# A change to a kernel

A Trainium2 kernel in raw Bass. Each change is traced through the code before it is run; then its result is given, and at the end why.

## The inputs

From the reference program:

~~~python
D_MODEL = 2048
BATCH = 1
SEQ = 256
DEPTH = 1
DEC_BATCH = 8
DEC_SEQ = 1
PAST_LEN = 2048
PAGE_SIZE = 128
D_MIX = D_MODEL
D_HGRN = D_MIX // 2
HGRN_DK = 128
HGRN_DV = 128
HGRN_HEADS = D_HGRN // HGRN_DV
D_FORGET = HGRN_HEADS * HGRN_DK
D_POOL = D_MIX - D_HGRN
POOL_WINDOWS = (2, 4, 8, 16)
N_POOL = len(POOL_WINDOWS)
D_PG = D_POOL // N_POOL
POOL_BUF = max(POOL_WINDOWS) - 1
D_IN = 2 * D_FORGET + 2 * D_HGRN + D_POOL
D_FF = -(-(8 * D_MODEL) // (3 * 256)) * 256
PLE_DIM = 256
CHUNK = 16
EPS = 1e-6
kernel_name = "hymba_hgrn2_multiscale_pool_decoder"
_drawn_inputs = setup_inputs
def setup_inputs(seed: int = 0) -> dict:
    key = jax.random.key(seed)
    ks = jax.random.split(key, 20)
    f32 = jnp.float32
    def nrm(k, shape, scale):
        return jax.random.normal(k, shape, f32) * scale
    def gain(k, shape):
        return 1.0 + 0.02 * jax.random.normal(k, shape, f32)
    return {
        'x_prompt': nrm(ks[0], (BATCH, SEQ, D_MODEL), 1.0),
        'x_sample': nrm(ks[1], (DEC_BATCH, DEC_SEQ, D_MODEL), 1.0),
        'state_hgrn': nrm(ks[2], (DEPTH, DEC_BATCH, HGRN_HEADS, HGRN_DK, HGRN_DV), 0.5),
        'state_pool': nrm(ks[3], (DEPTH, DEC_BATCH, POOL_BUF, D_POOL), 1.0),
        'p_prompt': nrm(ks[4], (DEPTH, BATCH, SEQ, PLE_DIM), 1.0),
        'p_sample': nrm(ks[5], (DEPTH, DEC_BATCH, DEC_SEQ, PLE_DIM), 1.0),
        'g_mix': gain(ks[6], (DEPTH, D_MODEL)),
        'w_in': nrm(ks[7], (DEPTH, D_MODEL, D_IN), D_MODEL ** -0.5),
        'lb_logits': nrm(ks[8], (DEPTH, D_FORGET), 0.5),
        'g_head': gain(ks[9], (DEPTH, HGRN_DV)),
        'w_pool': nrm(ks[10], (DEPTH, N_POOL, D_PG, D_PG), D_PG ** -0.5),
        'pool_scale': gain(ks[11], (DEPTH, D_POOL)),
        'w_out': nrm(ks[12], (DEPTH, D_MIX, D_MODEL), D_MIX ** -0.5),
        'g_ffn': gain(ks[13], (DEPTH, D_MODEL)),
        'w_gate_up': nrm(ks[14], (DEPTH, D_MODEL, 2 * D_FF), D_MODEL ** -0.5),
        'w_down': nrm(ks[15], (DEPTH, D_FF, D_MODEL), D_FF ** -0.5),
        'w_ple': nrm(ks[16], (DEPTH, PLE_DIM, D_MODEL), PLE_DIM ** -0.5),
        'g_ple': gain(ks[17], (DEPTH, D_MODEL)),
        'w_ple_gate': nrm(ks[18], (DEPTH, D_MODEL, D_MODEL), D_MODEL ** -0.5),
        'g_final': gain(ks[19], (D_MODEL,)),
    }
def setup_inputs(seed=0):
    import zlib
    import numpy as np
    out = dict(_drawn_inputs(seed))
    spreads = {}
    factors = {'g_head': 7.106, 'pool_scale': 5.444, 'g_ffn': 4.746, 'g_ple': 7.438, 'g_final': 2.91}
    for name, (base, spread) in spreads.items():
        noise = np.random.default_rng([zlib.crc32(name.encode()), seed]).standard_normal(out[name].shape)
        drawn = base * np.exp(spread * noise) if base else spread * noise
        out[name] = __import__('jax').numpy.asarray(drawn.astype(out[name].dtype))
    for name, factor in factors.items():
        out[name] = (out[name] * factor).astype(out[name].dtype)
    return out
~~~

## The kernel

This version passes the check below. Parts that the changes do not touch are left out, as marked.

~~~python
from contextlib import ExitStack
import numpy as np
import concourse.bass as bass
from concourse import mybir
ALU = mybir.AluOpType
ACT = mybir.ActivationFunctionType
F32 = mybir.dt.float32
F16 = mybir.dt.float16
U8 = mybir.dt.uint8
P = 128
D = 2048
KT = D // P
# ... lines 13 to 25 left out
LEVELS = 8
COLS = 512
BLOCK_KT = 2
TPG = COLS // P
# ... lines 30 to 43 left out
VEC_AT = {}
# ... lines 45 to 94 left out
for _ in range(OUT_GROUPS - 1):
    S_OUT_O.append(Stage(S_OUT_O[-1] if S_OUT_O else S_IN, 1, 4))
S_POOL = Stage(S_OUT_O[-1], 1, 2, closed=True)
S_OUT_O.append(Stage(S_POOL, 1, 4))
for _ in range(OUT_GROUPS):
    S_OUT_P.append(Stage(S_OUT_P[-1] if S_OUT_P else S_OUT_O[-1], 1, 4))
# ... lines 101 to 109 left out
IN_HALF = (0, 0, 0, 1, 1, 1, 0, 1, 0, 1)
IN_GATED = (0, 1, 3, 4, 6, 7)
# ... lines 112 to 180 left out
MASKS = P + 2 * (P - 2)
# ... lines 182 to 187 left out
def build(nc, io):
    with ExitStack() as ctx:
# ... lines 190 to 226 left out
        masks_f = big[:, 5 * D:5 * D + MASKS]
# ... lines 228 to 253 left out
        ident = sb("ident", [P, P])
        ones = sb("ones", [P, P])
        ident16 = sb("ident16", [P, P], F16)
        masks = sb("masks", [P, MASKS], U8)
# ... lines 258 to 295 left out
        id_in, c_in, v_in, p_in, buf_in = sem("id_in"), sem("c_in"), sem("v_in"), sem("p_in"), sem("buf_in")
# ... lines 297 to 301 left out
        x_blk_in, masks_ready, x_ready = sem("x_blk_in"), sem("masks_ready"), sem("x_ready")
# ... lines 303 to 329 left out
        w_in, w_out, w_ple, w_down, w_gate = (rows(io[n]) for n in ("w_in", "w_out", "w_ple", "w_down", "w_ple_gate"))
        w_gu = io["w_gate_up"].rearrange("o (k p) (s n) -> p (o k) s n", p=P, s=2)
        w_pool = io["w_pool"].rearrange("o g (k p) n -> p (o g) k n", p=P)
        block = ctx.enter_context(nc.Block())
        @block.sync
        def _(sp):
# ... lines 336 to 341 left out
                    dst = dst.rearrange("p (k s n) -> p k s n", k=BLOCK_KT, s=2)
                    for half in range(2):
                        sp.dma_start(dst[:, :, half, :], src[:, :, half, :]).then_inc(landed[s], 16)
                    return
                if len(src.shape) == 3:
                    dst = dst.rearrange("p (k n) -> p k n", k=src.shape[1])
                elif len(src.shape) == 4:
                    dst = dst.rearrange("p (g k n) -> p g k n", g=src.shape[1], k=src.shape[2])
                sp.dma_start(dst, src).then_inc(landed[s], 16)
            def std(w):
                return lambda i, j: w[:, 2 * j:2 * j + 2, bass.ds(i * COLS, COLS)]
            def one_tile(w):
                return lambda i, j: w[:, 8 * (j % 2):8 * (j % 2) + 8, (i * TPG + j // 2) * P:(i * TPG + j // 2 + 1) * P]
            def gate_up(i, j):
                return w_gu[:, 2 * j:2 * j + 2, :, bass.ds(i * 256, 256)]
            sp.dma_start(x_tok[:, 0, :], io["x_prompt"][0, 0:P, :]).then_inc(x_in[0], 16)
            sp.dma_start(x_tok[:, 1, :], io["x_prompt"][0, P:SEQ, :]).then_inc(x_in[1], 16)
            for i in range(S_IN.groups):
                for j in range(8):
                    load(S_IN, i, j, std(w_in)(IN_COLS[i], j), first=i == 0 and j < RAW_SLOTS)
            for i, st in enumerate(S_OUT_O):
                if i == OUT_GROUPS - 1:
                    for j in range(2):
                        load(S_POOL, 0, j, w_pool[:, 2 * j:2 * j + 2, :, :])
                for j in range(4):
                    load(st, 0, j, std(w_out)(i, j))
            for i, st in enumerate(S_OUT_P):
                for j in range(4):
                    load(st, 0, j, std(w_out)(i, 4 + j))
            for j in range(4):
                load(S_PLE, 0, j, w_ple[:, :, j * COLS:(j + 1) * COLS])
            with sp.Fori(0, S_FFN.groups) as i:
                for j in range(8):
                    load(S_FFN, i, j, gate_up(i, j))
            with sp.Fori(0, S_DOWN.groups) as i:
                for j in range(S_DOWN.bpg):
                    load(S_DOWN, i, j, std(w_down)(i, j))
            for j in range(8):
                load(S_GATE, 0, j, std(w_gate)(0, j))
            with sp.Fori(1, S_GATE.groups - 1) as i:
                for j in range(8):
                    load(S_GATE, i, j, std(w_gate)(i, j))
            for j in range(8):
                load(S_GATE, S_GATE.groups - 1, j, one_tile(w_gate)(S_GATE.groups - 1, j))
            for n, cols in enumerate((slice(0, Y_CUT), slice(Y_CUT, D))):
                sp.wait_ge(y_scaled_dve, n + 1)
                if n == 1:
                    sp.wait_ge(drained["dve"], drain_of("yp_3_0")[1])
                sp.dma_start(io["y_prompt"][0, 0:P, cols], y_tok[:, 0, cols]).then_inc(stored, 16)
            sp.wait_ge(y_scaled_dve, 3)
            sp.wait_ge(drained["act"], drain_of("yq_3")[1])
            sp.dma_start(io["y_sample"][:, 0, :].rearrange("b (c d) -> b c d", c=4), y_smp.rearrange("b (c d) -> b c d", c=4))\
                .then_inc(stored, 16)
            sp.wait_ge(stored, 16 * 5)
            sp.wait_ge(buf_stored, 16 * 3)
            sp.wait_ge(sf_out, 16 * QUADS)
            sp.wait_ge(state_out[0], 16 * PAIRS)
            sp.wait_ge(state_out[1], 16 * PAIRS)
        @block.gpsimd
        def _(pool):
            def load_state(h):
                pool.dma_start(state[:, h % 2, :, :], io["state_hgrn"][0, :, h, :, :].rearrange("b d v -> d b v"))\
                    .then_inc(state_in[h % 2], 16)
            for name, n in VEC_ROWS:
                at = VEC_AT[name][0]
                src = io[name].rearrange("a (k p) -> (a k) p", p=P) if name != "g_final" else \
# ... lines 408 to 414 stand in the diff
            pool.dma_start(ple_smp, io["p_sample"][0, :, 0, :]).then_inc(p_in, 16)
            pool.wait_ge(lo_done, 8)
            load_state(0)
            load_state(1)
            pool.wait_ge(drained["dve"], drain_of(f"n1_{KT - 1}")[1])
            pool.dma_start(buf_tok, io["state_pool"][0].rearrange("b j c -> (b j) c")).then_inc(buf_in, 16)
            pool.dma_start(io["new_pool_sample"][0, :, 0:POOL_BUF - 1, :], io["state_pool"][0, :, 1:POOL_BUF, :])\
                .then_inc(buf_stored, 16)
            nc.gpsimd.memset(scores[:, 0:2], 0.0)
            nc.gpsimd.memset(kv_wide[0], 0.0)
            for n in range(2):
                last = nc.gpsimd.memset(win[n][:, :, 0:WPAD], 0.0)
            last.then_inc(zero_ready, 1)
            pool.wait_ge(masks_ready, 1)
            def x_blocks(ns):
                for n in ns:
                    m, q = n // 4, n % 4
                    pool.wait_ge(lo_done, X_LOAD_AT + AHEAD + 2 * n // 3)
                    src = io["x_prompt"][0, 32 * m:32 * m + 32, :].rearrange("r (k q f) -> r k q f", q=4, f=32)
                    pool.dma_start(x_blk[32 * q:32 * q + 32, :, 32 * m:32 * m + 32], src[:, :, q, :]).then_inc(x_blk_in, 16)
            x_blocks(range(X_FIRST))
            for p in range(PAIRS):
                for h in (2 * p, 2 * p + 1):
                    pool.wait_ge(drained["dve"], drain_of(f"ou_{p}_3")[1])
                    pool.dma_start(io["new_hgrn_sample"][0, :, h, :, :].rearrange("b d v -> d b v"),
                                   state[:, h % 2, :, :]).then_inc(state_out[h % 2], 16)
                if p == 0:
                    x_blocks(range(X_FIRST, 4 * (SEQ // 32)))
                if p + 1 < PAIRS:
                    for h in (2 * p + 2, 2 * p + 3):
                        pool.wait_ge(s_lo_ready, h - 1)
                        pool.wait_ge(state_out[h % 2], 16 * (p + 1))
                        load_state(h)
                if p == 1:
                    pool.wait_ge(job_done, job_value("sb"))
                    nc.gpsimd.memset(kv_wide[1], 0.0).then_inc(zero_ready, 1)
            pool.wait_ge(drained["act"], drain_of("ut_1")[1])
            pool.dma_start(io["new_pool_prompt"][0, 0, :, :], u_last[0:POOL_BUF, :]).then_inc(buf_stored, 16)
            pool.dma_start(io["new_pool_sample"][0, :, POOL_BUF - 1, :], u_last[POOL_BUF:, :]).then_inc(buf_stored, 16)
            for k in range(1, KT, 2):
                pool.wait_ge(n_hi_ready, KT + k + 1)
                pool.wait_ge(xn_ready, X_SCALED + k + 1)
                nc.gpsimd.tensor_tensor(n_lo[:, k, :], ntmp(k), n_hi[:, k, :], ALU.subtract).then_inc(n_odd, 1)
        @block.scalar
        def _(act):
            def split(st, i, j):
                act.wait_ge(landed[st.raw_slot(j)], 16 * st.landed(i, j))
                b = st.block(i, j)
                if not (isinstance(b, int) and b < HL_SLOTS):
                    act.wait_ge(used, b - st.hl_before(i, j) + 1)
                nc.scalar.activation(hi[:, st.hl_slot(j), :], raw[:, st.raw_slot(j), :], ACT.Copy,
                                     scale=WSCALE).then_inc(hi_done, 1)
            def gates(st, i, ns, c, j=0, reuse=False):
                for n in ns:
                    if reuse:
                        act.wait_ge(acc_free, st.tile(i, n) - (TPG - 1))
                    wait_tile(act, st, i, n, j)
                    if st is S_IN and IN_KIND[i] == "f":
                        head, tail, smp = pieces(gate_t[:, n, :])
                        nc.scalar.activation(head, acc[:, n, 0:P], ACT.Sigmoid, scale=c)
                        nc.scalar.activation(backwards(tail), acc[:, n, P:SEQ], ACT.Sigmoid, scale=c)
                        nc.scalar.activation(smp, acc[:, n, SEQ:TOK], ACT.Sigmoid, scale=c).then_inc(gate_ready, 1)
                        continue
                    nc.scalar.activation(gate_t[:, n, :], acc[:, n, 0:TOK], ACT.Sigmoid, scale=c).then_inc(gate_ready, 1)
            def group(st, i, evac, nxt=None, between=None, done=AHEAD, late=0):
                for j in range(done, st.bpg):
# ... lines 481 to 494 left out
            act.dma_start(ident[:], io["c_ident"]).then_inc(id_in, 16)
            act.dma_start(x_smp, io["x_sample"][:, 0, :]).then_inc(x_in[2], 16)
# ... lines 497 to 545 left out
            def pack_keys(c, l):
                if l == 0:
                    act.wait_ge(acc_free, TPG * (3 * c + 2))
                    if c:
                        wait_job(f"lv_{c - 1}_{LEVELS - 2}")
# ... lines 551 to 559 left out
            def quad_part(c, r):
# ... lines 561 to 587 left out
                elif r == 22:
# ... lines 589 to 594 left out
                    act.dma_start(io["new_hgrn_prompt"][0, 0, 4 * c:4 * c + 4].rearrange("h d v -> d h v"), s_final[:])\
# ... lines 596 to 706 left out
            for n, cols in enumerate((slice(0, Y_CUT), slice(Y_CUT, Y_LATE))):
# ... lines 708 to 715 left out
                act.dma_start(io["y_prompt"][0, P:SEQ, cols], y_tok[:, 1, cols]).then_inc(stored, 16)
# ... lines 717 to 719 left out
        def _(dve):
            links = [0]
            stt, ts, tt = nc.vector.scalar_tensor_tensor, nc.vector.tensor_scalar, nc.vector.tensor_tensor
            def link(ins):
                if isinstance(ins, str):
                    dve.wait_ge(drained["dve"], drain_of(ins)[1])
                    return
                links[0] += 1
                ins.then_inc(chain, 1)
                dve.wait_ge(chain, links[0])
# ... lines 730 to 746 left out
            def newton(r, v, tmp):
                link(stt(tmp, r, -0.5, r, ALU.mult, ALU.mult))
                link(tt(tmp, tmp, v, ALU.mult))
                return stt(r, tmp, 1.5, r, ALU.add, ALU.mult)
            def token_rstd(name, n):
                ts(ss[:, 0:2], bank(name)[:, 0:2], 1.0 / D, EPS, ALU.mult, ALU.add)
                link(drain(ts(ss[0:NSAMP, 2:3], bank(name)[0:NSAMP, 2:3], 1.0 / D, EPS, ALU.mult, ALU.add), name))
# ... lines 754 to 756 left out
            def rstd_row(name, n):
                link(drain(ts(h_sq, bank(name)[:, 0:TOK], 1.0 / D, EPS, ALU.mult, ALU.add), name))
                nc.vector.reciprocal(rstd_bc, h_sq).then_inc(mean_ready, 1)
                dve.wait_ge(rstd_ready, n)
                return newton(rstd_bc, h_sq, tg32[:, 0, :])
            def drain(ins, name):
                ins.then_inc(drained["dve"], 1)
                return name
            def bank(name):
                return wrk[:, JOB[name] % JOB_BANKS, :]
            nc.vector.memset(idle16, 0.0).then_inc(idle_ready, 1)
            nc.vector.memset(ones[:], 1.0)
            nc.vector.memset(ss[:], 1.0)
            nc.vector.memset(ss10, 1.0).then_inc(const_ready, 1)
            dve.wait_ge(const_ready, 1)
            def half_squares(a):
                dve.wait_ge(x_in[a], 16)
                x = x_tok[:, a, HALF_D:]
                link(nc.vector.tensor_tensor_reduce(junk[:, HALF_D:], x, x, 1.0, 0.0, ALU.mult, ALU.add, sq_dve[:, a:a + 1]))
            half_squares(0)
            wait_job("xs")
            x_s = h_all[:, :, SEQ:TOK]
            link(drain(nc.vector.tensor_copy(x_s, bank("xs")[:, 0:KT * NSAMP].rearrange("p (k b) -> p k b", b=NSAMP)), "xs"))
            link(tt(xs_sq, x_s, x_s, ALU.mult))
            nc.vector.reduce_sum(xs_ssq, xs_sq.rearrange("p k b -> p b k"), axis=mybir.AxisListType.X).then_inc(xq_ready, 1)
            half_squares(1)
            wait_job("xq")
            drain(ts(ss10[:, 2:], bank("xq")[:, 0:NSAMP], 1.0 / D, EPS, ALU.mult, ALU.add), "xq")
            dve.wait_ge(sq_ready, 2)
            link(tt(ss10[:, 0:2], sq_act, sq_dve, ALU.add))
            link(ts(ss10[:, 0:2], ss10[:, 0:2], 1.0 / D, EPS, ALU.mult, ALU.add))
            dve.wait_ge(drained["dve"], drain_of("xq")[1])
            nc.vector.reciprocal(rs10, ss10).then_inc(mean_ready, 1)
            wait_job("vec")
            drain(nc.vector.tensor_copy(vec[:], bank("vec")[:, 0:NVEC]), "vec")
            dve.wait_ge(drained["dve"], drain_of("vec")[1])
            def v(name):
                at, n = VEC_AT[name]
                return vec[:, at:at + n]
            ts(gm8[:], v("g_mix"), NSCALE, None, ALU.mult).then_inc(const_ready, 1)
            dve.wait_ge(const_ready, 2)
            link(tt(xs_n, x_s, gm8[:].unsqueeze(2).to_broadcast([P, KT, NSAMP]), ALU.mult))
            dve.wait_ge(rstd_ready, 1)
            newton(rs10, ss10, nt10).then_inc(rs0_ready, 1)
            dve.wait_ge(rs0_ready, 1)
            def x_scaled(a, c):
                cols = slice(c * COLS, (c + 1) * COLS)
                ts(xn_tok[:, a, cols], x_tok[:, a, cols], rs10[:, a:a + 1], None, ALU.mult).then_inc(xn_ready, 1)
            def vectors():
                ts(gf8[:], v("g_ffn"), NSCALE, None, ALU.mult)
                ts(gh8[:], v("g_head"), NSCALE, None, ALU.mult)
                ts(ps8[:], v("pool_scale"), NSCALE * C_N, None, ALU.mult)
                tt(lbt[:, 0, :], v("lb_logits"), v("lb_logits"), ALU.subtract).then_inc(const_ready, 1)
            x_scaled(0, 0)
            tt(xs_n, xs_n, rs10[:, 2:].unsqueeze(1).to_broadcast([P, KT, NSAMP]), ALU.mult).then_inc(xs_ready, 1)
            split(S_IN, 0, 0)
            dve.wait_ge(ns_hi, 1)
            tt(n_lo[:, :, SEQ:TOK], xs_n, n_hi[:, :, SEQ:TOK], ALU.subtract).then_inc(ns_ready, 1)
            for k in range(KT):
                if k in EARLY_SPLITS:
                    split(S_IN, 0, EARLY_SPLITS.index(k) + 1)
                if k in (1, 3, 5):
                    x_scaled(0, k // 2 + 1)
                if k == VEC_K:
                    vectors()
                dve.wait_ge(n_hi_ready, k + 1)
                drain(stt(n_lo[:, k, 0:SEQ], bank(f"n1_{k}")[:, 0:SEQ], gm8[:, k:k + 1], n_hi[:, k, 0:SEQ],
# ... lines 824 to 832 stand in the diff
                link(ts(lbt[:, 3, :], lbt[:, 0, :], -1.0, 1.0, ALU.mult, ALU.add))
                link(ts(nomlb[:], lbt[:, 3, :], -1.0, None, ALU.mult))
            def ple_tokens():
                for k in range(2):
                    wait_job(f"pt_{k}")
                    link(ts(pt_hi[:, k, :], bank(f"pt_{k}")[:, 0:TOK], NSCALE, None, ALU.mult))
                    drain(stt(pt_lo[:, k, :], bank(f"pt_{k}")[:, 0:TOK], NSCALE, pt_hi[:, k, :],
                              ALU.mult, ALU.subtract), f"pt_{k}")
            def one(x, i, n=0):
                return x[:, bass.ds(i * TPG + n, 1)]
            def tile_of(x, i, n):
                return one(x, i, n).rearrange("p a t -> p (a t)")
            def evict_in(i):
                if i not in IN_GATED:
                    return
                gate0, at = IN_GATED.index(i) * TPG, TPG * IN_HALF[i]
                for n in range(TPG):
                    dve.wait_ge(gate_ready, gate0 + n + 1)
                    k = at + n
                    if IN_KIND[i] == "f":
                        ts(f_all[:, k, :], gate_t[:, n, :], lbt[:, 3, k:k + 1], lbt[:, 0, k:k + 1], ALU.mult, ALU.add)
                        ts(k_all[:, k, :], gate_t[:, n, :], nomlb[:, k:k + 1], lbt[:, 3, k:k + 1], ALU.mult, ALU.add)\
                            .then_inc(acc_free, 1)
                    elif IN_KIND[i] == "q":
                        head, tail, smp = pieces(q_all[:, k, :])
                        for dst, src, gate in zip((head, backwards(tail), smp), pieces(acc[:, n, :]), pieces(gate_t[:, n, :])):
                            last = stt(dst, src, C_N * QSCALE, gate, ALU.mult, ALU.mult)
                        last.then_inc(acc_free, 1)
                    else:
                        stt(sg_all[:, k, :], acc[:, n, 0:TOK], C_N, gate_t[:, n, :], ALU.mult, ALU.mult).then_inc(acc_free, 1)
            def halves(x, l):
                return x.rearrange("p h (n s k) -> p h n s k", s=2, k=1 << l)
            def level(c, l):
                hs, size = slice(4 * c, 4 * c + 4), 1 << l
                q, k, f = (halves(x[:, hs, 0:SEQ], l) for x in (q_all, k_all, f_all))
                wait_job(f"lv_{c}_{l}" if l < LEVELS - 1 else f"cr_{c}")
                dve.wait_ge(tot_ready, 7 * c + l)
                if l == LEVELS - 1:
                    shape = [P, 4, 1, size]
                    tt(k[:, :, :, 0], k[:, :, :, 0], f[:, :, :, 1, 0:1].to_broadcast(shape), ALU.mult).then_inc(lev_ready, 1)
                    return
                n = P // (2 * size)
                shape = [P, 4, n, size]
                for x, first in ((q, 1), (k, 0)):
                    for a in range(2):
                        at, own, other = slice(a * n, (a + 1) * n), first ^ a, 1 - (first ^ a)
                        last = tt(x[:, :, at, own], x[:, :, at, own], f[:, :, at, other, 0:1].to_broadcast(shape), ALU.mult)
                    last.then_inc(lev_ready, 1)
            def level_total(c, l):
                f = halves(f_all[:, 4 * c:4 * c + 4, 0:SEQ], l)
                dve.wait_ge(lev_ready, 16 * c + 2 * l + 3)
                tt(f[:, :, :, 0, 0], f[:, :, :, 0, 0], f[:, :, :, 1, 0], ALU.mult).then_inc(tot_ready, 1)
            def pair_states(p, bs):
                for h in range(2):
                    dve.wait_ge(state_in[h], 16 * (p + 1))
                for bb in bs:
                    name = f"ou_{p}_{bb}"
                    wait_job(name)
                    for n in range(4):
                        h, b = n // 2, 4 * (n % 2) + bb
                        s = state[:, h, b, :]
                        last = stt(s, s, f_all[:, 2 * p + h, SEQ + b:SEQ + b + 1], bank(name)[:, n * P:(n + 1) * P],
                                   ALU.mult, ALU.add)
                    drain(last, name)
            def sample_halves(c):
                hs, wide = slice(4 * c, 4 * c + 4), kv_wide[c]
# ... lines 899 to 901 left out
                link(ts(q16[:, hs, :, 0], q_s, Q_UP, None, ALU.mult))
# ... lines 903 to 906 left out
                link(nc.vector.tensor_copy(wide[1][:, :, :, 0:4:2], src[1]))
                tt(wide[0][:, :, :, 2:4], src[0], wide[0][:, :, :, 0:2], ALU.subtract)
                tt(wide[1][:, :, :, 1:4:2], src[1], wide[1][:, :, :, 0:4:2], ALU.subtract).then_inc(kv4_ready, 1)
            def take_diagonal(c):
# ... lines 911 to 914 left out
                for a in range(2):
                    wait_job(f"dg_{c}_{a}")
                    drain(nc.vector.copy_predicated(scores[:, a], masks[:, 0:P].unsqueeze(1).to_broadcast([P, 4, P]),
                                                    bank(f"dg_{c}_{a}").rearrange("p (h t) -> p h t", h=4)), f"dg_{c}_{a}")
            def take_scores(c, l):
# ... lines 920 to 922 left out
                if l == LEVELS - 2:
# ... lines 924 to 928 left out
                for a in range(2):
                    at = P + 2 * (P - (P >> l)) + a * n
                    mask = masks[:, at:at + n].unsqueeze(2)
# ... lines 932 to 950 left out
            def sample_rest(p, r):
# ... lines 952 to 957 left out
                elif r == 10:
# ... lines 959 to 961 left out
                    link(nc.vector.tensor_copy(o_smp[:, hs, :], parts[:, :, :, 1]))
                    drain(tt(o_smp[:, hs, :], o_smp[:, hs, :], parts[:, :, :, 0], ALU.add), f"os_{p}")
            def window(g):
# ... lines 965 to 970 left out
                link(tt(dst[:, :, WPAD + 1:], u[:, :, 1:SEQ], u[:, :, 0:SEQ - 1], ALU.add))
                m, n = 2, 1
                while m < w:
                    last, dst = dst, win[n % 2]
                    link(tt(dst[:, :, WPAD:], last[:, :, WPAD:], last[:, :, WPAD - m:WPAD - m + SEQ], ALU.add))
                    m, n = 2 * m, n + 1
                link(stt(dst[:, :, WPAD:WPAD + 16], dst[:, :, WPAD:WPAD + 16], float(w),
                         rcnt[:, g, :].unsqueeze(1).to_broadcast([P, 2, 16]), ALU.mult, ALU.mult))
                stt(u, dst[:, :, WPAD:], 1.0 / w, u, ALU.mult, ALU.subtract).then_inc(pool_ready, 1)
            def sample_windows():
                wait_job("ut_1")
                u_s = u_all[:, :, SEQ:TOK]
                link(tt(sb_sum[:], sb_sum[:], u_s, ALU.add))
# ... lines 984 to 1002 left out
            def sample_mix(c):
                hs = slice(4 * c, 4 * c + 4)
                link(stt(o_smp[:, hs], o_smp[:, hs], gh8[:, 0:1], sg_all[:, hs, SEQ:TOK], ALU.mult, ALU.mult))
                link(nc.vector.tensor_copy(m_hi[:, hs, SEQ:TOK], o_smp[:, hs]))
# ... lines 1007 to 1023 left out
            for b in range(MIX_END):
# ... lines 1025 to 1060 left out
                if b == RMS_AT:
                    dve.wait_ge(drained["act"], drain_of(f"o_{PAIRS - 1}")[1])
                    link(ts(ss_o[:], ss_o[:], 1.0 / P, EPS, ALU.mult, ALU.add))
                    nc.vector.reciprocal(rs_o[:], ss_o[:]).then_inc(mean_ready, 1)
                if b == ROOT_AT + 1:
                    dve.wait_ge(rstd_ready, 3)
                    link(newton(rs_o[:], ss_o[:], rt[:].rearrange("p (h a) -> p h a", a=2)))
# ... lines 1068 to 1070 left out
                if b == SAMPLE_ROOT_AT + 1:
                    dve.wait_ge(rstd_ready, 4)
                    link(newton(o_sq[:], o_ms[:], gate_t[:, 0, 0:HEADS * NSAMP].rearrange("p (h b) -> p h b", b=NSAMP)))
                    link(tt(o_smp[:], o_smp[:], o_sq[:], ALU.mult))
# ... lines 1075 to 1086 left out
                if b == OSS_AT:
                    wait_job("oss")
                    link(drain(ts(o_ms[:], bank("oss")[:, 0:64].rearrange("p (h b) -> p h b", b=NSAMP), 1.0 / P,
# ... lines 1090 to 1106 left out
            for a in range(2):
                ts(diag[:, a * P:(a + 1) * P], ident[:], rs[:, a:a + 1], None, ALU.mult)
            ts(diag_smp, ident[0:NSAMP, 0:NSAMP], rs[0:NSAMP, 2:3], None, ALU.mult).then_inc(diag_ready, 1)
# ... lines 1110 to 1193 left out
            at, n = VEC_AT["g_ple"]
            g_ple = vec[:, at:at + n]
# ... lines 1196 to 1228 left out
            link(drain(ts(ssp[0:NSAMP, 2:3], bank("ya")[0:NSAMP, 2:3], 1.0 / D, EPS, ALU.mult, ALU.add), "ya"))
# ... lines 1230 to 1232 left out
            link(drain(stt(ss[0:NSAMP, 2:3], bank("ys")[0:NSAMP, 2:3], 1.0 / D, ssp[0:NSAMP, 2:3], ALU.mult, ALU.add), "ys"))
# ... lines 1234 to 1243 left out
        def _(pe):
# ... lines 1245 to 1258 left out
            def stream(st, i, x_hi, x_lo, ready=None, layout=None, sigmoid_frees=False, woven=None):
                for j in range(st.bpg):
# ... lines 1261 to 1268 left out
                    for n in (j // 2,) if narrow else range(TPG):
# ... lines 1270 to 1278 left out
                        for kk in range(8 if narrow else BLOCK_KT):
                            at, kt = layout(j, n, kk) if layout else (kk * COLS + n * P, BLOCK_KT * j + kk)
                            if narrow:
                                at, kt = kk * P, 8 * (j % 2) + kk
                            wh = hi[:, st.hl_slot(j), at:at + P]
                            wl = lo[:, st.hl_slot(j), at:at + P]
# ... lines 1285 to 1317 left out
            for k in range(KT):
                last = nc.tensor.transpose(out[:, k * NSAMP:(k + 1) * NSAMP], x_smp[:, k * P:(k + 1) * P],
                                           ident[0:NSAMP, 0:NSAMP])
# ... lines 1321 to 1327 left out
            nc.tensor.transpose(job("vec")[:, 0:NVEC], vec_rows, ident[0:NVEC, 0:NVEC]).then_inc(job_done, 1)
# ... lines 1329 to 1333 left out
            def n_features(k):
# ... lines 1335 to 1338 left out
                nc.tensor.transpose(out[:, 0:P], xn_tok[:, 0, k * P:(k + 1) * P], ident[:])
                yield
                nc.tensor.transpose(out[:, P:SEQ], xn_tok[:, 1, k * P:(k + 1) * P], ident[:]).then_inc(job_done, 1)
# ... lines 1342 to 1355 left out
            def ple_features():
                pe.wait_ge(p_in, 32)
                outs = [job(f"pt_{k}") for k in range(2)]
                for k, out in enumerate(outs):
                    for a in range(2):
                        nc.tensor.transpose(out[:, a * P:(a + 1) * P], ple_tok[:, a, k * P:(k + 1) * P], ident[:])
                        yield
                for k, out in enumerate(outs):
                    nc.tensor.transpose(out[:, SEQ:TOK], ple_smp[:, k * P:(k + 1) * P], ident[0:NSAMP, 0:NSAMP])\
                        .then_inc(job_done, 1)
                yield
            def sample_kv(p):
                pe.wait_ge(kv4_ready, p // 2 + 1)
                out = job(f"kv_{p}").bitcast(F16)
                for n in range(8):
                    at = 16 * (p % 2) + 4 * (n % 4)
                    last = nc.tensor.transpose(out[:, n * P:(n + 1) * P],
                                               kv_wide[p // 2][:, n // 4, at:at + 4, :].rearrange("p c r -> p (c r)"),
# ... lines 1374 to 1377 left out
            def prompt_v(p):
                out = job(f"vt_{p}")
                for n in range(4):
                    last = nc.tensor.transpose(out[:, n * P:(n + 1) * P],
                                               v_all[:, 2 * p + n // 2, (n % 2) * P:(n % 2 + 1) * P], ident[:])
# ... lines 1383 to 1406 left out
            def level_scores(c, l):
# ... lines 1408 to 1411 left out
                for h in range(4):
                    q = q_all[:, 4 * c + h, 0:SEQ]
                    right = bass.AP(q.tensor, q.offset + size, [list(q.ap[0]), [P - size, 2], [2 * size, P >> (l + 1)], [1, size]])
                    last = mm(out[:, h * P:(h + 1) * P].rearrange("p (a n k) -> p a n k", a=2, k=size), k_pack[:, h, :], right,
# ... lines 1416 to 1428 left out
            def end_keys(p):
                out = job(f"ks_{p}")
                pe.wait_ge(lev_ready, 16 * (p // 2) + 16)
                for n in range(4):
                    last = nc.tensor.transpose(out[:, n * P:(n + 1) * P],
                                               k_all[:, 2 * p + n // 2, (n % 2) * P:(n % 2 + 1) * P], ident[:])
                    if n == 3:
                        last.then_inc(job_done, 1)
                    yield
            def pair_out(p):
                c = p // 2
                out = job(f"o_{p}")
                pe.wait_ge(drained["dve"], drain_of(f"lv_{c}_{LEVELS - 2}")[1])
                pe.wait_ge(drained["act"], drain_of(f"cr_{c}")[1])
                for h in range(2):
                    hq = 2 * (p % 2) + h
                    mm(out[:, 2 * h * P:(2 * h + 1) * P], scores[:, 0, hq, :], v_tok[:, hq, 0, :], start=True, stop=True)
                    yield
                    o1 = out[:, (2 * h + 1) * P:(2 * h + 2) * P]
                    mm(o1, scores[:, 2, hq, :], v_tok[:, hq, 0, :], start=True, stop=False)
                    yield
                    last = mm(o1, scores[:, 1, hq, :], v_tok[:, hq, 1, :], start=False, stop=True)
                    if h == 1:
                        last.then_inc(job_done, 1)
                    yield
            def end_states(c):
                out = job(f"sf_{c}")
                pe.wait_ge(drained["act"], drain_of(f"ks_{2 * c + 1}")[1])
                for h in range(4):
                    mm(out[:, h * P:(h + 1) * P], k_end_tok[:, h, 0, :], v_tok[:, h, 0, :], start=True, stop=False)
                    yield
                    last = mm(out[:, h * P:(h + 1) * P], k_end_tok[:, h, 1, :], v_tok[:, h, 1, :], start=False, stop=True)
                    if h == 3:
                        last.then_inc(job_done, 1)
                    yield
            def quad_jobs(c, r):
                if r == 0:
                    yield from diagonal(c)
                elif r in range(2, 16, 2):
                    yield from level_scores(c, r // 2 - 1)
                elif r in (9, 11):
                    yield from prompt_v(2 * c + (r - 9) // 2)
                elif r == 16:
                    yield from cross_scores(c)
                elif r in (18, 19):
                    yield from end_keys(2 * c + r - 18)
                elif r in (20, 21):
                    yield from pair_out(2 * c + r - 20)
                elif r == 22:
                    yield from end_states(c)
            def sample_jobs(p, r):
                if r == 0:
                    yield from sample_kv(p)
                elif r in (2, 4):
                    outer(p, (r - 2, r - 1))
                    yield
                elif r == 10:
                    out = job(f"os_{p}")
                    pe.wait_ge(q16_ready, p // 2 + 1)
                    pe.wait_ge(s_lo_ready, 2 * p + 2)
                    for n in range(2 * NSAMP):
                        h, b = n // NSAMP, n % NSAMP
                        mm(out[:, 2 * n:2 * n + 2], s_hi[h][:, b, :], q16[:, 2 * p + h, b, 0:2], start=True, stop=False)
                        last = mm(out[:, 2 * n:2 * n + 1], s_lo[h][:, b, :], q16[:, 2 * p + h, b, 0:1],
                                  start=False, stop=True)
                    last.then_inc(job_done, 1)
# ... lines 1495 to 1501 stand in the diff
                              start=True, stop=True)
                    if k == 7:
                        last.then_inc(job_done, 1)
                    yield
            def last_u(n):
                pe.wait_ge(acc_free, (9 + n) * TPG)
                out = job(f"ut_{n}")
                for k in range(4):
                    last = nc.tensor.transpose(out[0:POOL_BUF + NSAMP, k * P:(k + 1) * P],
                                               u_all[:, 4 * n + k, SEQ - POOL_BUF:TOK], ident[:])
                    if k == 3:
                        last.then_inc(job_done, 1)
                    yield
            def sample_sums():
                out = job("oss")
                pe.wait_ge(osq_ready, 1)
                mm(out[:, 0:64], ones[:], o_sq[:].rearrange("p h b -> p (h b)"), start=True, stop=True).then_inc(job_done, 1)
                yield
            def o_features(j):
                out = job(f"ot_{j}")
                pe.wait_ge(xn_o, 4 * (j + 1))
                for n in range(4):
                    last = nc.tensor.transpose(out[:, n * P:(n + 1) * P], o_tok[:, 2 * j + n // 2, n % 2, :],
                                               backwards(ident[:]) if n % 2 else ident[:])
                    if n == 3:
                        last.then_inc(job_done, 1)
                    yield
            def in_jobs(b):
                if b == PT_AT:
                    yield from ple_features()
                for c in range(QUADS):
                    yield from quad_jobs(c, b - QUAD_AT[c])
                for p in range(PAIRS):
                    yield from sample_jobs(p, b - SAMPLE_AT[p])
                if b == BUF_AT:
                    yield from buffer_sums()
                if b in U_LAST_AT:
                    yield from last_u(U_LAST_AT.index(b))
                if b == OSS_AT:
                    yield from sample_sums()
                if b in O_MIX_AT:
                    yield from o_features(O_MIX_AT.index(b))
            for i in range(1, S_IN.groups):
                stream(S_IN, i, n_hi, n_lo, woven=lambda j: in_jobs(8 * i + j))
            def out_ready(j):
                if j == 0:
                    pe.wait_ge(drained["dve"], drain_of("ot_1")[1])
                    pe.wait_ge(mix_ready, 2)
                if j == 2:
                    pe.wait_ge(drained["dve"], drain_of(f"ot_{PAIRS - 1}")[1])
            for i, st in enumerate(S_OUT_O):
                if i == OUT_GROUPS - 1:
                    pe.wait_ge(pd_ready, 2)
                    stream(S_POOL, 0, pd_hi, pd_lo,
                           layout=lambda j, n, kk: ((n // 2 * 2 + kk) * 256 + n % 2 * P, 2 * (2 * j + n // 2) + kk))
                stream(st, 0, m_hi, m_lo, ready=out_ready if i == 0 else None,
                       woven=lambda j: in_jobs(IN_BLOCKS + 4 * i + j))
            pe.wait_ge(acc_free, S_POOL.t_end)
            for st in S_OUT_P:
                stream(st, 0, m_hi, m_lo, layout=lambda j, n, kk: (kk * COLS + n * P, 8 + BLOCK_KT * j + kk))
            def token_sums(name, summed, value):
                out = job(name)
                pe.wait_ge(summed, value)
                for n in range(3):
                    m = P if n < 2 else NSAMP
                    last = mm(out[0:m, n:n + 1], h_ssq[:, n * P:n * P + m], ones[:, 0:1], start=True, stop=True)
# ... lines 1568 to 1570 left out
                    token_sums("hs", out_chain, TPG + KT)
                if j == 2:
                    out = job("hb")
                    pe.wait_ge(diag_ready, 1)
                    mm(out[:, 0:SEQ], ones[:], diag, start=True, stop=True)
                    mm(out[:, SEQ:TOK], ones[0:NSAMP, :], diag_smp, start=True, stop=True).then_inc(job_done, 1)
            stream(S_PLE, 0, pt_hi, pt_lo, ready=sum_h, layout=lambda j, n, kk: (kk * COLS + n * P, kk))
            def ffn_ready(j):
                pe.wait_ge(n_ready, j + 1)
                pe.wait_ge(n_odd, j + 1)
            with pe.Fori(0, S_FFN.groups) as i:
                stream(S_FFN, i, n_hi, n_lo, ready=ffn_ready)
            out = job("es")
            pe.wait_ge(esum_ready, 2 * KT)
            mm(out[:, 0:TOK], ones[:], e_ssq, start=True, stop=True).then_inc(job_done, 1)
            with pe.Fori(0, S_DOWN.groups) as i:
                stream(S_DOWN, i, ff_hi, ff_lo, ready=lambda j: pe.wait_ge(ff_ready, j + 1))
            def y_transposes(c):
                ks = Y_GROUPS[c]
                pe.wait_ge(hg_ready, ks[-1] + 1)
                for a in range(2):
                    out = job(f"yp_{c}_{a}")
                    for n, k in enumerate(ks):
                        last = nc.tensor.transpose(out[:, n * P:(n + 1) * P], h_all[:, k, a * P:(a + 1) * P], ident[:])
                        if k == ks[-1]:
                            last.then_inc(job_done, 1)
                        yield
                out = job(f"yq_{c}")
                for n, k in enumerate(ks):
                    last = nc.tensor.transpose(out[0:NSAMP, n * P:(n + 1) * P], h_all[:, k, SEQ:TOK], ident[:])
                last.then_inc(job_done, 1)
                yield
            stream(S_GATE, 0, n_hi, n_lo, ready=lambda j: pe.wait_ge(n_ready, KT // 2 + 2 * j + 2))
            with pe.Fori(1, S_GATE.groups - 1) as i:
                stream(S_GATE, i, n_hi, n_lo, sigmoid_frees=True)
            stream(S_GATE, S_GATE.groups - 1, n_hi, n_lo, sigmoid_frees=True,
                   woven=lambda j: y_transposes(Y_AT.index(j)) if j in Y_AT else iter(()))
            def square_sums(name, src, done):
                out = job(name)
                pe.wait_ge(gate_chain, done)
                for n in range(3):
                    m = P if n < 2 else NSAMP
                    last = mm(out[0:m, n:n + 1], src[:, n * P:n * P + m], ones[:, 0:1], start=True, stop=True)
                last.then_inc(job_done, 1)
            def late_y(out, a, ks):
                rows, toks = (P, slice(a * P, (a + 1) * P)) if a < 2 else (NSAMP, slice(SEQ, TOK))
                for k in ks:
                    last = nc.tensor.transpose(out[0:rows, (k - 12) * P:(k - 11) * P], h_all[:, k, toks], ident[:])
                return last
            square_sums("ya", h_ssq, (KT - 1) * 3)
            pe.wait_ge(hg_ready, KT - 1)
            late = [job(f"yp_3_{a}") for a in range(2)]
            for a in range(2):
                late_y(late[a], a, range(12, 15))
            square_sums("ys", h_sq, (KT - 1) * 3 + 2)
            pe.wait_ge(hg_ready, KT)
            for a in range(2):
                late_y(late[a], a, (15,)).then_inc(job_done, 1)
            late_y(job("yq_3"), 2, range(12, 16)).then_inc(job_done, 1)
_INS = ["x_prompt", "x_sample", "state_hgrn", "state_pool", "p_prompt", "p_sample", "g_mix", "w_in", "lb_logits",
        "g_head", "w_pool", "pool_scale", "w_out", "g_ffn", "w_gate_up", "w_down", "w_ple", "g_ple", "w_ple_gate",
        "g_final"]
_OUTS = [("y_prompt", (1, SEQ, D)), ("y_sample", (NSAMP, 1, D)), ("new_hgrn_prompt", (1, 1, HEADS, DK, P)),
         ("new_pool_prompt", (1, 1, POOL_BUF, 1024)), ("new_hgrn_sample", (1, NSAMP, HEADS, DK, P)),
         ("new_pool_sample", (1, NSAMP, POOL_BUF, 1024))]
# ... lines 1636 to 1644 stand in the diff
    win = np.zeros((NSAMP, POOL_BUF, 4, NSAMP), np.float32)
    for g, w in enumerate(WINDOWS):
        rcnt[:, g] = 1.0 / np.minimum(np.arange(16) + 1, w)
        for b in range(NSAMP):
            win[b, POOL_BUF - (w - 1):, g, b] = 1.0
    return {"c_ident": np.eye(P, dtype=np.float32), "c_masks": masks, "c_rcnt": rcnt, "c_delta": delta,
            "c_win": win.reshape(NSAMP * POOL_BUF, 4, NSAMP)}
def kernel(**inputs):
    import concourse.bacc as _bacc
    from concourse.bass_utils import run_bass_kernel_spmd as _run
    nc = _bacc.Bacc("TRN2", target_bir_lowering=False, num_devices=1)
    arrays, io = {}, {}
    given = {n: np.ascontiguousarray(inputs[n]) for n in _INS} | _constants()
    for name, a in given.items():
        arrays[f"in_{name}_dram"] = a
        io[name] = nc.dram_tensor(f"in_{name}_dram", a.shape, mybir.dt.from_np(a.dtype), kind="ExternalInput").ap()
    for name, shape in _OUTS:
        io[name] = nc.dram_tensor(f"out_{name}_dram", shape, F32, kind="ExternalOutput").ap()
    build(nc, io)
    r = _run(nc, [arrays], core_ids=[0])
    return tuple(r.results[0][f"out_{name}_dram"] for name, _ in _OUTS)
~~~

## The check

Each version is built for the chip and then run in the instruction-level simulator with its race detector on. The run must end, and the outputs must be finite and agree with the reference within bounds. A version can fail by a data race, a semaphore race, a deadlock, NaN or inf, wrong values, a read of memory that it has not written, or a refusal by the build. The simulator fills memory that was never written with NaN and refuses most reads of bytes that still belong to an earlier tile.

## Change 1, to the kernel above

~~~diff
--- before.py
+++ after.py
@@ -408,7 +408,6 @@
                     io[name].rearrange("(k p) -> k p", p=P)
                 pool.dma_start(vec_rows[at:at + n, :], src).then_inc(v_in, 16)
             pool.wait_ge(x_in[1], 16)
-            pool.dma_start(masks_f, io["c_masks"]).then_inc(c_in, 16)
             pool.dma_start(rcnt[:], io["c_rcnt"]).then_inc(c_in, 16)
             pool.dma_start(win_sel[:], io["c_win"]).then_inc(c_in, 16)
             pool.dma_start(ple_tok, io["p_prompt"][0, 0].rearrange("(a p) d -> p a d", p=P)).then_inc(p_in, 16)
@@ -824,9 +823,17 @@
                           ALU.mult, ALU.subtract), f"n1_{k}")
             def constants():
                 dve.wait_ge(rstd_ready, 2)
-                dve.wait_ge(c_in, 48)
+                dve.wait_ge(c_in, 32)
                 nc.vector.tensor_copy(ident16[:], ident[:])
-                nc.vector.tensor_copy(masks[:], masks_f).then_inc(masks_ready, 1)
+                nc.vector.tensor_copy(masks[:, 0:P], ident[:])
+                for l in range(LEVELS - 2):
+                    for a in range(2):
+                        at, n = P + 2 * (P - (P >> l)) + a * (64 >> l), 64 >> l
+                        last = nc.vector.reduce_sum(masks_f[:, at:at + n],
+                                                    ident[:].rearrange("p (n s k) -> p n s k", s=2, k=1 << l)[:, :, a],
+                                                    axis=mybir.AxisListType.X)
+                link(last)
+                nc.vector.tensor_copy(masks[:, P:], masks_f[:, P:]).then_inc(masks_ready, 1)
                 link(nc.vector.reciprocal(lbt[:, 2, :], lbt[:, 1, :]))
                 link(tt(lbt[:, 2, :], lbt[:, 1, :], lbt[:, 2, :], ALU.mult))
                 link(tt(lbt[:, 0, :], lbt[:, 2, :], lbt[:, 2, :], ALU.subtract))
@@ -1495,7 +1502,7 @@
                     yield
             def buffer_sums():
                 pe.wait_ge(buf_in, 16)
-                pe.wait_ge(c_in, 16 * 3)
+                pe.wait_ge(c_in, 16 * 2)
                 out = job("sb")
                 for k in range(8):
                     last = mm(out[:, k * NSAMP:(k + 1) * NSAMP], buf_tok[:, k * P:(k + 1) * P], win_sel[:, k // 2, :],
@@ -1636,9 +1643,9 @@
 def _constants():
     s, t = np.arange(P)[:, None], np.arange(P)[None, :]
     masks = [s == t]
-    for l in range(LEVELS - 2):
-        for a in range(2):
-            masks.append((s >> (l + 1) == t[:, 0:64 >> l]) & ((s >> l) % 2 == a))
+    for l in range(LEVELS - 1):
+        right = t[:, (t[0] >> l) % 2 == 1]
+        masks.append((s >> (l + 1) == right >> (l + 1)) & ((s >> l) % 2 == 0))
     masks = np.concatenate(masks, 1).astype(np.float32)
     delta = np.tile(np.eye(NSAMP, dtype=np.float32), (4, 1))
     rcnt = np.zeros((P, 4, 16), np.float32)
~~~

### Trace

**Step 1. The diff, hunk by hunk.**
- Pool queue: the DMA of `io["c_masks"]` into `masks_f` is removed, with its `c_in` increment of 16.
- `constants()`, wait: `c_in` 48 becomes 32.
- `constants()`, body: `masks[:, 0:P]` now comes from `ident`. Twelve `reduce_sum` instructions write `masks_f[:, P:]` from views of `ident`. A `link(last)` follows, then a copy of `masks_f[:, P:]` into `masks[:, P:]` that increments `masks_ready`.
- `buffer_sums`: `c_in` 48 becomes 32.
- `_constants()`: the host array `c_masks` gets another shape and other contents.

**Step 2. The `c_in` count.** The remaining increments are `pool.dma_start(rcnt[:], ...)` and `pool.dma_start(win_sel[:], ...)`, 16 each, so the total is 32. Both printed waits now ask for 32, which is everything in flight. A partial sum cannot meet either wait, because two DMAs at full count make exactly 32. The DMA page of the Trainium skill says that only the full count means that all data has landed, and 32 is the full count. A `c_in` wait in the lines left out cannot be judged. In the printed lines no 48 is left.

**Step 3. Does the removed DMA take an ordering with it?** `pool.wait_ge(x_in[1], 16)` stays in place. The DMA's completion guarded only `masks_f`, `rcnt` and `win_sel` through `c_in`. The last two keep their increments, and `masks_f` is now written by the Vector engine itself. The wait on `masks_ready` on the Pool queue, before `x_blocks`, is also unchanged.

**Step 4. Column arithmetic of the new masks.** `MASKS = P + 2 * (P - 2)` = 380.
- l=0: n=64, `at` = 128 for a=0 and 192 for a=1, ending at 256.
- l=1: n=32, `at` = 128 + 2*(128-64) = 256 and 288, ending at 320.
- l=3: n=8, `at` = 128 + 2*(128-16) = 352 and 360, ending at 368.
- l=5: n=2, `at` = 128 + 2*(128-4) = 376 and 378, ending at 380.

In between, l=2 covers 320 to 352 and l=4 covers 368 to 376. Columns 128 to 379 are therefore all written, with no gap or overlap. The copy reads `masks_f[:, P:]`, exactly those 252 columns. Columns 0 to 127 of `masks_f` are never written now, and the new copy does not read them.

**Step 5. Are the values the same?** The view `"p (n s k) -> p n s k"` with s=2 and k=1<<l has n = 128/(2<<l) = 64>>l, which equals the output width. Taking `[:, :, a]` leaves [128, n, k]. Column t of that view covers positions t*2^(l+1) + a*2^l + k. On partition s the identity holds a 1 only at position s, so the sum is 1 exactly when `s >> (l+1) == t` and `(s >> l) % 2 == a`.

The old table held the same expression. For l=0, s=5: t=2, a=1 gives position 5, sum 1. For l=5, s=100: t=1, a=1 covers 96 to 127, sum 1. Each sum is 0 or 1, exact in fp32. `masks[:, 0:P]` from `ident` equals `s == t`.

**Step 6. Is the reduce legal?** At l=0 the innermost dimension has count 1, with shapes [128, 64, 1] in and [128, 64] out. The reduced axis is still the last one, so each of 64 outputs takes one element. Both operands are in SBUF and start at partition 0. `_constants()` builds fp32 masks, and the old DMA placed them in `masks_f`. The dtype line of `big` is left out, but `masks_f` then feeds a converting copy to the U8 tile, which fits fp32. The sum does not go directly into U8.

**Step 7. Is `ident` in place when the Vector engine reads it?** `ident` is loaded by the `act` queue with `id_in`. The Vector engine earlier passes `wait_job("xs")`, whose transposes use `ident[0:NSAMP, 0:NSAMP]`. The old code's read `tensor_copy(ident16[:], ident[:])` stands at the same point, before the new ones. The wait for `id_in` inside the PE's left-out lines is not visible, but a transpose of valid `xs` data needs the full identity DMA, and one semaphore covers it. The new reads add no earlier point.

**Step 8. Read after write inside the Vector queue.** The skill's Vector page warns that the DRAIN does not make a same-engine read-after-write safe. Here the final copy reads what twelve reduces wrote. `link(last)` puts `ins.then_inc(chain, 1)` on the twelfth and then `dve.wait_ge(chain, links[0])`. That page describes the queue as strict FIFO, with the next op not starting until the pipe is empty when held, and all these reduces use start quadrant 0. Does one increment cover the eleven before it? The skill's PSUM page says the Vector queue is strict FIFO, and the instructions run through one pipeline, so the twelfth's completion follows the others'. The twelve write disjoint columns. The counter in `links` stays consistent, since `link` increments it in step with the semaphore.

**Step 9. Who else uses the bytes of `masks_f`?** The region is `big[:, 5 * D:5 * D + MASKS]`, and its neighbours are in left-out lines. Formerly its contents had to survive from the early DMA until the copy in `constants()`. Any tenant in that interval would have spoiled the masks, so there was none. A tenant before the DMA could be ordered to it only by `x_in[1]`, and the Vector engine has passed `half_squares(1)`, which waits `x_in[1]`. A later tenant such as `x_blk` comes after `masks_ready`, still attached to the last reader of `masks_f`.

**Step 10. Later readers of `masks`.** `take_diagonal` and `take_scores` run on the same engine. `masks[:, 0:P]` precedes `link(last)`, and the tail copy precedes `link(nc.vector.reciprocal(lbt[:, 2, :], ...))`; both are complete when those waits pass. `take_scores` uses `at = P + 2 * (P - (P >> l)) + a * n`, the same layout.

**Step 11. The host table.** `right` is [1, 64] per level, giving [128, 64] for seven levels plus [128, 128]: 576 columns, a valid concatenation. `dram_tensor` takes its shape from the array, and no printed instruction reads `io["c_masks"]`. The level-major contents, which would be wrong for the kernel, never reach it.

**Step 12. Progress.** The Vector engine does more work before `masks_ready`, and no new cross-engine wait appears. No cycle arises.

**Step 13. Forecast.** No fault was found. The riskiest new access is the copy from `masks_f[:, P:]` right after the reduces; `link(last)` closes it, and `masks_ready` on that copy holds back the next tenant. What risk remains lies in a hidden `c_in` wait or in how the builder treats the size-1 reduce. The version should pass.

Verdict before the run: it passes the check (chance of passing: 88 in 100).

### Result

The version passed the check. It also gave the right result on a Trainium2 chip.

## Why change 1 passed

A near version deadlocked:

~~~text
DeadlockException: Deadlock detected!
simulate(): machine quiescent with 7 timeline(s) still parked — deadlock:
  The program has branches, so an instruction said to be still to come may never run.
  Core 0: PE is stuck at I-5823 (EventSemaphore, just before kernel.py:1508): c_in (Sem117) is 32 and must be >= 48. Everything found on this core that adds to it has run; PL I-709 (DMACopy, kernel.py:412) is the last in program order.
  Core 0: DVE is stuck at I-2688 (TensorCopy, kernel.py:1063): job_done (Sem110) is 52 and must be >= 53. PE I-5838 (Matmult, kernel.py:1508) would add 1, but comes 15 instructions after I-5823, where PE is stuck; 51 more instructions would add to it.
[cut]
~~~

From that version to this one:

~~~diff
--- before.py
+++ after.py
@@ -1503,5 +1503,5 @@
             def buffer_sums():
                 pe.wait_ge(buf_in, 16)
-                pe.wait_ge(c_in, 16 * 3)
+                pe.wait_ge(c_in, 16 * 2)
                 out = job("sb")
                 for k in range(8):
~~~

The most fragile place is the count on `c_in`. Removing the `masks_f` DMA leaves two increments of 16, from `rcnt` and `win_sel`, so 32 is the most that semaphore can reach. Both printed waits must drop to it: `dve.wait_ge(c_in, 32)` in `constants()` and `pe.wait_ge(c_in, 16 * 2)` in `buffer_sums`. A wait is met only if the increments that exist reach its value. That rule comes from the code and the message. The DMA page adds that only the full count shows that the data has landed, and 32 is that full count.

The near version differs only in the PE line, which kept `16 * 3`. Its message says `c_in` "is 32 and must be >= 48", with every adder already run. PE stops there, so the Vector engine stays stuck on `job_done` at 52, needing 53. The next addition comes 15 instructions after PE's stuck wait.

The values hold as well. The twelve reduces fill columns 128 to 379 of `masks_f` with the 0 or 1 values of the old table, and `link(last)` stands before the copy that reads them.

The trace in hindsight. The forecast was right. Step 2 decided it, with two DMAs of 16 against two waits of 32; steps 4, 5 and 8 covered the new mask values and their read. One attribution is false: step 8 says that the Vector page describes the queue as strict FIFO, which that page does not state; the PSUM page does, as the step says further on, so its conclusion stands. Step 2 left hidden `c_in` waits open, and step 13 the size-1 reduce; the pass and the correct chip result settle both for this version. Step 7 rested on the left-out wait for `id_in`, and step 10's "the same layout" on the left-out value of `n` in `take_scores`. Step 9 offered `x_blk` as a later tenant of `masks_f` although its place is not printed, and it inferred the earlier tenants from the old DMA's lifetime.

To carry over. When a DMA that increments a shared semaphore is removed, add up the increments that remain and check every wait on that semaphore, on every engine, against the new total. Where compute replaces the loaded data, also check the columns written and the wait before their first read.
